# A change to a kernel

A Trainium2 kernel in Tile. Each change is traced through the code before it is run; then its result is given, and at the end why.

## The inputs

From the reference program:

~~~python
D_MODEL = 2048
BATCH = 1
SEQ = 512
DEPTH = 1
CHUNK = 64
D_MIX = D_MODEL
D_HGRN = D_MIX // 2
HGRN_HEAD_DIM = 128
HGRN_HEADS = D_HGRN // HGRN_HEAD_DIM
D_SSM = D_MIX - D_HGRN
SSM_HEAD_DIM = 64
SSM_HEADS = D_SSM // SSM_HEAD_DIM
SSM_GROUPS = 4
SSM_HPG = SSM_HEADS // SSM_GROUPS
SSM_STATE = 128
SSM_CONV = 4
SSM_CONV_DIM = D_SSM + 2 * SSM_GROUPS * SSM_STATE
D_IN_PROJ = 4 * D_HGRN + D_SSM + SSM_CONV_DIM + SSM_HEADS
D_FF = 5632
FFN_CONV = 3
N_MOD = 6
EPS = 1e-6
DT_MIN = 1e-3
DT_MAX = 1e-1
A_MIN = 1.0
A_MAX = 16.0
kernel_name = 'hybrid_hgrn2_ssd_convffn_adaln'
_first_inputs = setup_inputs
_narrow_inputs = setup_inputs
~~~

The reference program's inputs, by name, type and shape:

~~~text
x: float32 [1, 512, 2048]
c: float32 [1, 2048]
w_mod: float32 [1, 2048, 12288]
b_mod: float32 [1, 12288]
norm1_w: float32 [1, 2048]
w_in: float32 [1, 2048, 7184]
hgrn_lb: float32 [2, 1024]
hgrn_gnorm_w: float32 [1, 1024]
ssd_conv_w: float32 [1, 4, 2048]
ssd_conv_b: float32 [1, 2048]
ssd_dt_bias: float32 [1, 16]
ssd_a_log: float32 [1, 16]
ssd_d: float32 [1, 16]
ssd_norm_w: float32 [1, 1024]
w_out: float32 [1, 2048, 2048]
norm2_w: float32 [1, 2048]
ffn_w_up: float32 [1, 2048, 11264]
ffn_conv_w: float32 [1, 3, 11264]
ffn_conv_b: float32 [1, 11264]
ffn_w_down: float32 [1, 5632, 2048]
final_norm_w: float32 [2048]
~~~

## The kernel

This version passes the check below. Parts that the changes do not touch are left out, as marked.

~~~python
from contextlib import ExitStack
import concourse.bass as bass
from concourse import mybir
from concourse._compat import with_exitstack
from concourse.masks import make_identity
F32 = mybir.dt.float32
F32R = mybir.dt.float32r
I8 = mybir.dt.int8
AF = mybir.ActivationFunctionType
ALU = mybir.AluOpType
PSUM = bass.MemoryType.PSUM
P = 128
S = 512
NT = S // P
D = 2048
KT = D // P
DH = 1024
HEADS = 8
GROUPS = 4
HPG = 4
HD = 64
DFF = 5632
NF = DFF // P
EPS = 1e-6
C_Q, C_F, C_V, C_G, C_Z, C_X, C_B, C_C, C_DT = 0, 1024, 2048, 3072, 4096, 5120, 6144, 6656, 7168
SEGMENTS = ((0, 0, 2), (1, 0, 2), (2, 0, 4), (1, 2, 6), (0, 2, 8), (2, 4, 10), (1, 6, 12), (None, 0, 16),
            (2, 10, 16), (0, 8, 16), (1, 12, 16))
LEVELS = (1, 2, 4, 8, 16, 32, 64)
# ... lines 29 to 35 left out
):
    nc = tc.nc
    xd = x.rearrange("b s d -> (b s) d")
    outd = out.rearrange("b s d -> (b s) d")
    wmod, win, wout, wup, wdn = w_mod[0], w_in[0], w_out[0], ffn_w_up[0], ffn_w_down[0]
    cst = ctx.enter_context(tc.tile_pool(name="cst", bufs=1))
    big = ctx.enter_context(tc.tile_pool(name="big", bufs=15))
    wst = ctx.enter_context(tc.tile_pool(name="wst", bufs=5))
    modp = ctx.enter_context(tc.tile_pool(name="modp", bufs=2))
    tmp = ctx.enter_context(tc.tile_pool(name="tmp", bufs=9))
    sml = ctx.enter_context(tc.tile_pool(name="sml", bufs=3))
    psa = ctx.enter_context(tc.tile_pool(name="psa", bufs=6, space=PSUM))
    psm = ctx.enter_context(tc.tile_pool(name="psm", bufs=2, space=PSUM))
    uid = [0]
    def nm(s):
        uid[0] += 1
        return f"{s}_{uid[0]}"
    def E(dtype=F32, name="e", tag="e"):
        return big.tile([P, 2048], dtype, tag=tag, name=nm(name), bufs={"e": 13, "y": 2, "a": 2}[tag])
    def T(name="t", dtype=F32):
        return tmp.tile([P, 512], dtype, tag="t", name=nm(name))
    wide = [0]
    def ACC(name="acc"):
        if wide[0]:
            wide[0] += 1
            if wide[0] % 8 in (0, 1):
                return MIS(name)
        return psa.tile([P, 512], F32, tag="acc", name=nm(name))
    def MIS(name="mis"):
        return psm.tile([P, 512], F32, tag="mis", name=nm(name))
    def SM(cols, name="s"):
        return sml.tile([P, cols], F32, tag=f"s{cols}", name=nm(name))
    def CT(shape, name, dtype=F32):
        return cst.tile(shape, dtype, tag=name, name=name)
    V, A, G, PE = nc.vector, nc.scalar, nc.gpsimd, nc.tensor
    def bc(ap, shape):
        return ap.unsqueeze(len(ap.shape)).broadcast_to(shape)
# ... lines 73 to 92 left out
    V.memset(expo, -0.5)
    def vec_rows(parts, name, q=nc.gpsimd):
        rows = T(name + "r")
        r = 0
        for ap, k in parts:
            q.dma_start(out=rows[r:r + k, 0:P], in_=ap)
            r += k
        return rows, r, name
    def vec_t(rows, n, name):
        ps = MIS()
        PE.transpose(out=ps[:, 0:n], in_=rows[0:n, 0:P], identity=ident[0:n, 0:n])
        t = CT([P, n], name)
        V.tensor_copy(out=t, in_=ps[:, 0:n])
        return t
    def r1(ap):
        return ap.rearrange("o (r p) -> (o r) p", p=P)
    def r2(ap):
        return ap.rearrange("o w (r p) -> (o w r) p", p=P)
    rows_c = vec_rows([(r1(c), KT)], "cT", nc.sync)
    cT = vec_t(*rows_c)
    csig = SM(KT)
    A.activation(out=csig, in_=cT, func=AF.Sigmoid)
    V.tensor_tensor(out=cT, in0=cT, in1=csig, op=ALU.mult)
    def wchunk(dram, k0, nk, pieces):
        raw = wst.tile([P, 2, 512], F32, tag="raw", name=nm("raw"))
        hi = wst.tile([P, 2, 512], F32R, tag="hi", name=nm("whi"), bufs=2)
        lo = wst.tile([P, 2, 512], F32R, tag="lo", name=nm("wlo"), bufs=2)
        o = w = 0
        parts = []
        for c0, n in pieces:
            nc.sync.dma_start(
                out=raw[:, 0:nk, o:o + n],
                in_=dram[k0 * P:(k0 + nk) * P, c0:c0 + n].rearrange("(k p) n -> p k n", p=P))
            if n < P:
                shp = [P, nk, HD // n, n]
                parts.append((hi[:, 0:nk, o:o + HD].rearrange("p k (r n) -> p k r n", n=n),
                              hi[:, 0:nk, o + HD:o + P].rearrange("p k (r n) -> p k r n", n=n),
                              raw[:, 0:nk, o:o + n].unsqueeze(2).broadcast_to(shp)))
            else:
                w = o + n
            o += n
        if w:
            parts.insert(0, (hi[:, 0:nk, 0:w], lo[:, 0:nk, 0:w], raw[:, 0:nk, 0:w]))
        with tc.high_priority(offset=600):
            for h_, l_, r_ in parts:
                A.copy(out=h_, in_=r_)
                V.tensor_tensor(out=l_, in0=r_, in1=h_.bitcast(F32), op=ALU.subtract)
        return hi, lo
    def mm3(ps, lh, ll, rh, rl, first, last):
        PE.matmul(out=ps, lhsT=lh, rhs=rh, start=first, stop=False)
        PE.matmul(out=ps, lhsT=lh, rhs=rl, start=False, stop=False)
        PE.matmul(out=ps, lhsT=ll, rhs=rh, start=False, stop=last)
    modT = CT([P, 80], "modT")
    MCOL = {0: 0, 1: 16, 3: 32, 4: 48, 2: 64}
    def mod_unit(part, j4):
        acc = modp.tile([P, 512], F32, tag="macc", name=nm("macc"))
        c0 = part * D + j4 * 512
        last = None
        for q in range(9):
            if q < 8:
                m = wst.tile([P, 2, 512], F32, tag="raw", name=nm("m"))
                nc.sync.dma_start(out=m, in_=wmod[q * 256:(q + 1) * 256, c0:c0 + 512].rearrange(
                    "(k p) n -> p k n", p=P))
            for k in range(2 if q else 0):
                kt = 2 * q - 2 + k
                if kt == 0:
                    V.tensor_scalar(out=acc, in0=last[:, k, :], scalar1=cT[:, kt:kt + 1], scalar2=None, op0=ALU.mult)
                else:
                    V.scalar_tensor_tensor(out=acc, in0=last[:, k, :], scalar=cT[:, kt:kt + 1], in1=acc,
                                           op0=ALU.mult, op1=ALU.add)
            last = m
            if q < 8:
                yield
        ps = MIS()
        if part == 5:
            PE.matmul(out=ps, lhsT=ones, rhs=acc, start=True, stop=True)
            g = gates[part][:, j4 * 512:(j4 + 1) * 512]
            V.tensor_tensor(out=g, in0=g, in1=ps, op=ALU.add)
        else:
            for i in range(4):
                PE.matmul(out=ps[:, i:i + 1], lhsT=acc[:, i * P:(i + 1) * P], rhs=ones[:, 0:1], start=True, stop=True)
            k = 4 * j4
            o = MCOL[part] + k
            V.tensor_tensor(out=modT[:, o:o + 4], in0=ps[:, 0:4], in1=bT[:, part * 16 + k:part * 16 + k + 4],
                            op=ALU.add)
            if part == 4:
                V.scalar_tensor_tensor(out=modT[:, o:o + 4], in0=modT[:, o:o + 4], scalar=1.0, in1=n2T[:, k:k + 4],
                                       op0=ALU.add, op1=ALU.mult)
        yield
    bg = []
    rate, credit = [0], [0]
    def tick(n=None):
        credit[0] += rate[0] if n is None else n
        while credit[0] >= 1:
            credit[0] -= 1
            while bg:
                if next(bg[0], "end") == "end":
                    bg.pop(0)
                else:
                    break
    def mod_pair(j2):
        acc = modp.tile([P, 512], F32, tag="macc", name=nm("macc"))
        for q in range(8):
            m = wst.tile([P, 2, 512], F32, tag="raw", name=nm("m"))
            for i, part in enumerate((1, 0)):
                c0 = part * D + j2 * 256
                nc.sync.dma_start(out=m[:, :, i * 256:(i + 1) * 256],
                                  in_=wmod[q * 256:(q + 1) * 256, c0:c0 + 256].rearrange("(k p) n -> p k n", p=P))
            for k in range(2):
                kt = 2 * q + k
                if kt == 0:
                    V.tensor_scalar(out=acc, in0=m[:, k, :], scalar1=cT[:, kt:kt + 1], scalar2=None, op0=ALU.mult)
                else:
                    V.scalar_tensor_tensor(out=acc, in0=m[:, k, :], scalar=cT[:, kt:kt + 1], in1=acc,
                                           op0=ALU.mult, op1=ALU.add)
            yield
        with tc.high_priority(offset=3000 if j2 else 0):
            ps = MIS()
            for i in range(4):
                PE.matmul(out=ps[:, i:i + 1], lhsT=acc[:, i * P:(i + 1) * P], rhs=ones[:, 0:1], start=True, stop=True)
            k = 2 * j2
            V.tensor_tensor(out=modT[:, 16 + k:18 + k], in0=ps[:, 0:2], in1=bT[:, 16 + k:18 + k], op=ALU.add)
# ... lines 215 to 220 left out
    def gate_tile(part):
        g = E(name="gate", tag="a")
        nc.scalar.dma_start(out=g, in_=b_mod[0, part * D:(part + 1) * D].partition_broadcast(P))
        gates[part] = g
    def rstd_of(ssq, n, width):
        ms = SM(n, "ms")
        V.tensor_scalar(out=ms, in0=ssq, scalar1=1.0 / width, scalar2=EPS, op0=ALU.mult, op1=ALU.add)
        r = SM(n, "rstd")
        G.tensor_tensor(out=r, in0=ms, in1=expo[:, 0:n], op=ALU.pow)
        return r
    def rstd_bcast(rs):
        ps = MIS()
        for t in range(NT):
            PE.matmul(out=ps[:, t * P:(t + 1) * P], lhsT=rs[:, t:t + 1].broadcast_to([P, P]), rhs=ident,
                      start=True, stop=True)
        return ps
    def transposed_one(src, dst, k0, t, evac, ps, n=4):
        for j in range(n):
            PE.transpose(out=ps[:, j * P:(j + 1) * P], in_=src[:, (k0 + j) * P:(k0 + j + 1) * P], identity=ident)
        o = dst.rearrange("p (j s) -> p j s", j=4)[:, k0 % 4:k0 % 4 + n, t * P:(t + 1) * P]
        i = ps[:, 0:n * P].rearrange("p (j s) -> p j s", j=n)
        if evac % 2:
            A.copy(out=o, in_=i)
        else:
            V.tensor_copy(out=o, in_=i)
    def modulate(src, kt, rb, a, sh, hi, lo):
        t = T("hm")
        V.scalar_tensor_tensor(out=t, in0=src, scalar=a, in1=rb, op0=ALU.mult, op1=ALU.mult)
        A.activation(out=hi, in_=t, func=AF.Identity, bias=sh)
        V.scalar_tensor_tensor(out=lo, in0=t, scalar=sh, in1=hi.bitcast(F32), op0=ALU.add, op1=ALU.subtract)
    xs_ = [E(name="x") for _ in range(NT)]
    xT = [E(name="xT", tag="a" if q == 3 else "e") for q in range(4)]
    def x_load(t):
        nc.sync.dma_start(out=xs_[t], in_=xd[t * P:(t + 1) * P, :])
    xr = {}
    def x_rstd(t):
        ssq = SM(1, "ssq")
        A.activation(out=xbc[t].rearrange("p b s -> p (b s)"), in_=xs_[t], func=AF.Square, accum_out=ssq)
        ms = SM(1, "ms")
        xr[t] = r = SM(1, "rstd")
        A.activation(out=ms, in_=ssq, func=AF.Copy, scale=1.0 / D, bias=EPS)
        G.tensor_tensor(out=r, in0=ms, in1=expo[:, 0:1], op=ALU.pow)
    def x_norm(t):
        A.activation(out=xs_[t], in_=xs_[t], func=AF.Copy, scale=xr[t])
        for q in range(4):
            transposed_one(xs_[t], xT[q], 4 * q, t, q < 3, ACC())
    hhi = [None] * KT
    hlo = [None] * KT
    htiles = {}
    def h_slot(kt):
        q, j = divmod(kt, 4)
        if j == 0:
            htiles[q] = (E(F32R, "hhi"), E(F32R, "hlo"))
        hi, lo = htiles[q]
        hhi[kt], hlo[kt] = hi[:, j * 512:(j + 1) * 512], lo[:, j * 512:(j + 1) * 512]
    def make_h1(kt):
        h_slot(kt)
        src = xT[kt // 4][:, (kt % 4) * 512:(kt % 4 + 1) * 512]
        t = T("hm")
        A.activation(out=t, in_=src, func=AF.Identity, scale=modT[:, 16 + kt:17 + kt], bias=modT[:, kt:kt + 1])
        A.copy(out=hhi[kt], in_=t)
        V.tensor_tensor(out=hlo[kt], in0=t, in1=hhi[kt].bitcast(F32), op=ALU.subtract)
    def make_h2(kt, src, rb):
        h_slot(kt)
        modulate(src, kt, rb, modT[:, 48 + kt:49 + kt], modT[:, 32 + kt:33 + kt], hhi[kt], hlo[kt])
    ytile = []
    def yv(t):
        return ytile[t // 2].rearrange("p (t f) -> p t f", t=2)[:, t % 2, :]
    xbc = {}
    def ssd_block(ps, g, which):
        ch = {0: 2 * g, 1: 2 * g + 1, 2: 8 + g, 3: 12 + g}[which]
        y = T("cy")
        A.activation(out=y, in_=ps, func=AF.Identity, scale=cwT[:, 48 + ch:49 + ch], bias=cbT[:, ch:ch + 1])
        for k in (1, 2, 3):
            V.scalar_tensor_tensor(out=y[:, k:], in0=ps[:, :S - k], scalar=cwT[:, (3 - k) * 16 + ch:(3 - k) * 16 + ch + 1],
                                   in1=y[:, k:], op0=ALU.mult, op1=ALU.add)
        A.activation(out=xbc[g][:, which, :], in_=y, func=AF.Silu)
    drm = ctx.enter_context(tc.tile_pool(name="drm", bufs=1, space=bass.MemoryType.DRAM))
    acrow = drm.tile([64, P], F32, tag="acrow", name="acrow")
    dtt = CT([P, 64], "dtt")
    dta = CT([P, 64], "dta")
    negb = CT([P, 16, 4, 2], "negb")
    e3 = CT([P, 3, 64], "e3")
    def ssd_dt(src):
        pt = MIS()
        for t in range(NT):
            PE.transpose(out=pt[:, t * P:(t + 1) * P], in_=src[:, t * P:(t + 1) * P], identity=ident)
        xb, e, z, z2, p = (T(s_)[:, 0:64] for s_ in ("xb", "en", "zz", "z2", "pp"))
        def c4(t_):
            return t_.rearrange("p (c h) -> p c h", c=4)
        V.tensor_tensor(out=c4(xb), in0=c4(pt)[:, :, 0:16], in1=dtb.unsqueeze(1).broadcast_to([P, 4, 16]), op=ALU.add)
        V.tensor_tensor(out=c4(xb), in0=c4(pt)[:, :, 64:80], in1=c4(xb), op=ALU.add)
        V.scalar_tensor_tensor(out=e, in0=xb, scalar=-1.0, in1=xb, op0=ALU.mult, op1=ALU.min)
        A.activation(out=e, in_=e, func=AF.Exp)
# ... lines 315 to 323 left out
        V.scalar_tensor_tensor(out=dtt, in0=p, scalar=2.0, in1=xb, op0=ALU.mult, op1=ALU.add)
        V.tensor_tensor(out=c4(dta), in0=c4(dtt), in1=an.unsqueeze(1).broadcast_to([P, 4, 16]), op=ALU.mult)
        pc = MIS()
        for i, m in enumerate((tri, suf, ones, tri64, l1m)):
            PE.matmul(out=pc[:, i * 64:(i + 1) * 64], lhsT=m, rhs=dta, start=True, stop=True)
        A.activation(out=e3.rearrange("p a b -> p (a b)"), in_=pc[:, 0:192], func=AF.Exp)
        V.tensor_scalar(out=negb[:, :, :, 0].rearrange("p h c -> p c h"),
                        in0=pc[:, 192:256].rearrange("p (c h) -> p c h", h=16),
                        scalar1=-1.0, scalar2=None, op0=ALU.mult)
        V.tensor_copy(out=negb[:, :, :, 1].rearrange("p h c -> p c h"),
                      in_=pc[:, 256:320].rearrange("p (c h) -> p c h", h=16))
        pr = MIS()
        PE.matmul(out=pr[0:64, 0:P], lhsT=dta, rhs=tri64, start=True, stop=True)
        ar = T("acr")
        V.tensor_copy(out=ar[0:64, 0:P], in_=pr[0:64, 0:P])
        nc.gpsimd.dma_start(out=acrow, in_=ar[0:64, 0:P])
    def ssd_mix(g):
        xb = xbc[g]
        eac = e3[:, 0, :].rearrange("p (c h) -> p c h", h=16)
        dec = e3[:, 1, :].rearrange("p (c h) -> p c h", h=16)
        cdb = e3[:, 2, :].rearrange("p (c h) -> p c h", h=16)
        dt3 = dtt.rearrange("p (c h) -> p c h", h=16)
        hs = slice(4 * g, 4 * g + 4)
        if not ytile:
            ytile.extend([E(name="y", tag="y"), E(name="y", tag="y")])
        ea = E(name="xdt", tag="a")
        xdt = ea[:, 0:1024].rearrange("p (c f) -> p c f", c=4)
        xdec = ea[:, 1024:2048].rearrange("p (c f) -> p c f", c=4)
        def ycols(cp):
            return ytile[cp].rearrange("p (t f) -> p t f", t=2)[:, :, g * 256:(g + 1) * 256]
        def h4(ap):
            return ap.rearrange("p c (h f) -> p c h f", h=4)
        ps = MIS()
        for t in range(NT):
            PE.matmul(out=ps[:, t * P:(t + 1) * P], lhsT=xb[:, 2, t * P:(t + 1) * P],
                      rhs=xb[:, 3, t * P:(t + 1) * P], start=True, stop=True)
            yield 0
        cbm = T("cbm")
        V.tensor_tensor(out=cbm.rearrange("p (c t) -> p c t", c=4), in0=ps.rearrange("p (c t) -> p c t", c=4),
                        in1=tri.unsqueeze(1).broadcast_to([P, 4, P]), op=ALU.mult)
        mt = {}
        def decay(h):
            hh = 4 * g + h
            m = mt[h] = T("mm")
            nc.gpsimd.dma_start(out=m.rearrange("p (c t) -> p c t", c=4),
                                in_=acrow.rearrange("(c h) t -> h c t", h=16)[hh].partition_broadcast(P))
            m8 = m.rearrange("p (a t) -> p a t", a=8)
            V.tensor_tensor(out=m8, in0=m8, in1=bc(negb[:, hh, :, :].rearrange("p c b -> p (c b)"), [P, 8, 64]),
                            op=ALU.add)
            V.tensor_scalar(out=m, in0=m, scalar1=0.0, scalar2=None, op0=ALU.min)
            A.activation(out=m, in_=m, func=AF.Exp)
            V.tensor_tensor(out=m, in0=m, in1=cbm, op=ALU.mult)
        decay(0)
        for cp in range(2):
            ps = MIS()
            for cc in range(2):
                for b in range(2):
                    t = 2 * cp + cc
                    PE.transpose(out=ps[:, cc * 256 + b * P:cc * 256 + (b + 1) * P], in_=xb[:, b, t * P:(t + 1) * P],
                                 identity=ident)
                    yield 0
            xv = ps.rearrange("p (c h f) -> p c h f", c=2, h=4)
            shp = [P, 2, 4, HD]
# ... lines 387 to 392 left out
        ps = MIS()
        for t in range(NT):
            PE.transpose(out=ps[:, t * P:(t + 1) * P], in_=xb[:, 2, t * P:(t + 1) * P], identity=ident)
            yield 0
        A.copy(out=bt, in_=ps.rearrange("p (c f) -> p c f", c=4))
        yield 3
        hst = []
        pst = None
        for cch in range(3):
            if cch % 2 == 0:
                pst = MIS()
            pc = pst[:, (cch % 2) * 256:(cch % 2 + 1) * 256]
            PE.matmul(out=pc, lhsT=bt[:, cch, :], rhs=xdec[:, cch, :], start=True, stop=True)
            yield 0
            hn = xb[:, cch // 2, (cch % 2) * 256:(cch % 2 + 1) * 256]
            if cch == 0:
                V.tensor_copy(out=hn, in_=pc)
            else:
                V.tensor_tensor(out=hn.rearrange("p (h f) -> p h f", h=4), in0=hst[-1].rearrange("p (h f) -> p h f", h=4),
                                in1=bc(cdb[:, cch, hs], [P, 4, HD]), op=ALU.mult)
                V.tensor_tensor(out=hn, in0=hn, in1=pc, op=ALU.add)
            hst.append(hn)
        for h in range(4):
            if h < 3:
                decay(h + 1)
            ps = MIS()
            for cch in range(4):
                PE.matmul(out=ps[:, cch * HD:(cch + 1) * HD], lhsT=mt[h][:, cch * P:(cch + 1) * P],
                          rhs=xdt[:, cch, h * HD:(h + 1) * HD], start=True, stop=True)
                yield 0
            for cp in range(2):
                yh = ycols(cp)[:, :, h * HD:(h + 1) * HD]
                V.tensor_tensor(out=yh, in0=yh, in1=ps[:, cp * 128:(cp + 1) * 128].rearrange("p (t f) -> p t f", t=2),
                                op=ALU.add)
            if h < 3:
                ps = MIS()
                cch = h + 1
                PE.matmul(out=ps[:, 0:256], lhsT=xb[:, 3, cch * P:(cch + 1) * P], rhs=hst[h], start=True, stop=True)
                t = T("yo")[:, 0:256]
                V.tensor_tensor(out=t.rearrange("p (h f) -> p h f", h=4),
# ... lines 433 to 435 left out
                V.tensor_tensor(out=yo, in0=yo, in1=t, op=ALU.add)
                yield 0
    otile = []
    vtiles = {}
    orstd = CT([P, 8, 4], "orstd")
    def ov(t):
        return otile[t // 2].rearrange("p (t f) -> p t f", t=2)[:, t % 2, :]
    def slot(cch):
        return slice((cch % 2 * 2 + cch // 2) * P, (cch % 2 * 2 + cch // 2 + 1) * P)
    def in_slots(dst, src):
        d = dst.rearrange("p (e c s) -> p e c s", e=2, c=2)
        i = src.rearrange("p (c e s) -> p c e s", e=2, c=2)
        return ((d[:, 0, :, :], i[:, :, 0, :]), (d[:, 1, :, ::-1], i[:, :, 1, :]))
    def halves(t, lv, second, inner=None, base=0, pairs=2):
        a = t[:, 0:S]
        es = S // 2 - lv if second else S // 2 + lv
        inner = [1, lv] if inner is None else inner
        dims = [list(a.ap[0]), [es, 2], [2 * lv, pairs * P // (2 * lv)]] + [inner]
        return bass.AP(tensor=a.tensor, offset=a.offset + base + (lv if second else 0), ap=dims)
    def hgrn_f(ps, h, f, k):
        for o, i in in_slots(f, ps):
            A.activation(out=o, in_=i, func=AF.Sigmoid)
        V.tensor_scalar(out=f, in0=f, scalar1=omlT[:, h:h + 1], scalar2=lbT[:, h:h + 1], op0=ALU.mult, op1=ALU.add)
        for o, i in in_slots(k, ps):
            A.activation(out=o, in_=i, func=AF.Sigmoid, scale=-1.0)
        V.tensor_scalar(out=k, in0=k, scalar1=omlT[:, h:h + 1], scalar2=None, op0=ALU.mult)
    def hgrn_q(ps):
        q = T("q")
        for o, i in in_slots(q, ps):
            A.activation(out=o, in_=i, func=AF.Sigmoid)
        for o, i in in_slots(q, ps):
            V.tensor_tensor(out=o, in0=o, in1=i, op=ALU.mult)
        return q
    def hgrn_mix(h, f, k, q):
        vt = vtiles[h // 4].rearrange("p (c n) -> p c n", c=4)[:, :, (h % 4) * P:(h % 4 + 1) * P]
        ps = MIS()
        for cch in range(4):
            sl = slice(cch * P, (cch + 1) * P)
            PE.matmul(out=ps[:, sl], lhsT=k[:, sl], rhs=q[:, sl], start=True, stop=True)
            yield 0
        att = T("att")
        V.tensor_tensor(out=att.rearrange("p (c t) -> p c t", c=4), in0=ps.rearrange("p (c t) -> p c t", c=4),
                        in1=ident.unsqueeze(1).broadcast_to([P, 4, P]), op=ALU.mult)
        V.tensor_tensor(out=q, in0=q, in1=f, op=ALU.mult)
        yield 2
        for lv in LEVELS:
            kk = T("kk")[:, 0:256]
            A.copy(out=kk.rearrange("p (b e j) -> p e b j", e=2, j=lv), in_=halves(k, lv, False))
            ps = MIS()
            for pr in range(2):
                o = ps[:, 0:256].rearrange("p (e c b j) -> p e c b j", e=2, c=2, j=lv)[:, :, pr, :, :]
                PE.matmul(out=o, lhsT=kk[:, pr * P:(pr + 1) * P], rhs=halves(q, lv, True, base=pr * P, pairs=1),
                          start=True, stop=True)
                if pr == 0:
                    yield 0
            q2, k1 = halves(q, lv, True), halves(k, lv, False)
            V.tensor_tensor(out=k1, in0=k1, in1=halves(f, lv, True, inner=[0, lv]), op=ALU.mult)
            V.tensor_tensor(out=q2, in0=q2, in1=halves(f, lv, False, inner=[0, lv]), op=ALU.mult)
            V.copy_predicated(out=halves(att, lv, True), mask=lmask[lv].rearrange("p (e b j) -> p e b j", e=2, j=lv),
                              data=ps[:, 0:256].rearrange("p (e b j) -> p e b j", e=2, j=lv))
            fb = f.rearrange("p (e b two j) -> p e b two j", e=2, two=2, j=lv)
            V.tensor_tensor(out=fb[:, :, :, 0, 0], in0=fb[:, :, :, 0, 0], in1=fb[:, :, :, 1, 0], op=ALU.mult)
            yield 3
        kt_ = T("Kt")[:, 0:3 * P]
        ps = MIS()
        for cch in range(3):
            PE.transpose(out=ps[:, cch * P:(cch + 1) * P], in_=k[:, slot(cch)], identity=ident)
            yield 0
        A.copy(out=kt_, in_=ps[:, 0:3 * P])
        yield 1
        ps = MIS()
        for cch in range(3):
            sl = slice(cch * P, (cch + 1) * P)
            PE.matmul(out=ps[:, sl], lhsT=kt_[:, sl], rhs=vt[:, cch, :], start=True, stop=True)
            yield 0
        st = T("st")
        V.tensor_copy(out=st[:, 0:P], in_=ps[:, 0:P])
        for cch in (1, 2):
            V.scalar_tensor_tensor(out=st[:, cch * P:(cch + 1) * P], in0=st[:, (cch - 1) * P:cch * P],
                                   scalar=f[:, slot(cch).start:slot(cch).start + 1], in1=ps[:, cch * P:(cch + 1) * P],
                                   op0=ALU.mult, op1=ALU.add)
        fwd = T("fwd")
        for n, o in enumerate((att, q)):
            A.copy(out=fwd[:, n * 256:(n + 1) * 256].rearrange("p (c s) -> p c s", c=2),
                   in_=o[:, 256:512].rearrange("p (c s) -> p c s", c=2)[:, :, ::-1])
        def tokens(o, n, cch):
            return fwd[:, n * 256 + cch // 2 * P:n * 256 + (cch // 2 + 1) * P] if cch % 2 else o[:, slot(cch)]
        yield 1
        po = MIS()
        for cch in range(4):
            sl = slice(cch * P, (cch + 1) * P)
            PE.matmul(out=po[:, sl], lhsT=tokens(att, 0, cch), rhs=vt[:, cch, :], start=True, stop=(cch == 0))
            yield 0
            if cch > 0:
                PE.matmul(out=po[:, sl], lhsT=tokens(q, 1, cch), rhs=st[:, (cch - 1) * P:cch * P], start=False, stop=True)
                yield 0
        if not otile:
            otile.extend([E(name="o"), E(name="o")])
        for cp in range(2):
            A.copy(out=otile[cp].rearrange("p (t f) -> p t f", t=2)[:, :, h * P:(h + 1) * P],
                   in_=po[:, cp * 256:(cp + 1) * 256].rearrange("p (t f) -> p t f", t=2))
        sq = SM(4, "osq")
        for cch in range(4):
# ... lines 539 to 542 left out
    def flip_v(grp):
        for t in (1, 3):
            v = vtiles[grp][:, t * 512:(t + 1) * 512]
            ps = MIS()
            PE.matmul(out=ps, lhsT=flip, rhs=v, start=True, stop=True)
            A.copy(out=v, in_=ps)
            yield 0
    active, waiting = [], []
    def small(n=1):
        for g_ in active:
            g_[1] -= 1
        for _ in range(n):
            while len(active) < 2 and waiting:
                active.append([waiting.pop(0), 0])
            for g_ in active:
                if g_[1] <= 0:
                    active.remove(g_)
                    w = next(g_[0], None)
                    if w is not None:
                        g_[1] = w
                        active.append(g_)
                    break
    def drain():
        while active or waiting:
            small()
    def feat_group(pieces, blocks, chunk_src=win, kts=range(0, KT, 2), accs=None, span=(0, KT),
                   rhs=None, kk_in=False):
        accs = accs or [ACC() for _ in blocks]
        rh, rl = rhs or (hhi, hlo)
        for k0 in kts:
            hi, lo = wchunk(chunk_src, k0, 2, pieces)
            tick()
            nb = len(blocks)
            for it in range(2 * nb):
                kk, b = (it % 2, it // 2) if kk_in else divmod(it, nb)
                kt = k0 + kk
                a_, b_ = accs[b], blocks[b]
                lh, ll = hi[:, kk, b_], lo[:, kk, b_]
                if pieces[0][1] < P:
                    PE.matmul(out=a_, lhsT=lh, rhs=rh[kt], start=kt == span[0], stop=False)
                    PE.matmul(out=a_, lhsT=lh, rhs=rl[kt], start=False, stop=kt == span[1] - 1)
                else:
                    mm3(a_, lh, ll, rh[kt], rl[kt], kt == span[0], kt == span[1] - 1)
                small()
        return accs
    def tok_group(dram, c0, lhi, llo, order, w=512, before=None, kk_in=False):
        accs = [ACC()[:, 0:w] for _ in range(NT)]
        n = len(order)
        for i in range(0, n, 2):
            if before:
                before(order[i])
            hi, lo = wchunk(dram, order[i], 2, [(c0, w)])
            tick()
            for it in range(2 * NT):
                kk, t = (it % 2, it // 2) if kk_in else divmod(it, NT)
                kt = order[i] + kk
                ts = slice(t * P, (t + 1) * P)
                mm3(accs[t], lhi[kt][:, ts], llo[kt][:, ts], hi[:, kk, 0:w], lo[:, kk, 0:w],
                    i + kk == 0, i + kk == n - 1)
                small()
        return accs
    def bl(i):
        return slice(i * P, (i + 1) * P)
    lmask = {}
    def level_masks():
        one8 = tmp.tile([P, 256], I8, tag="t", name="one8")
# ... lines 609 to 632 left out
    def advance(p, q=8):
        while steps and steps[0] <= (p, q):
            next(gens[steps.pop(0)[0]], None)
    for t in range(NT):
        x_load(t)
    rows_1 = vec_rows([(r1(b_mod), 96), (r1(norm1_w), 16), (r1(norm2_w), 16)], "p1", nc.sync)
    for t in range(NT):
        x_rstd(t)
        x_norm(t)
# ... lines 642 to 650 left out
    def v_group(grp):
        accs = tok_group(win, C_V + 512 * grp, hhi, hlo, list(range(KT)), before=lambda kt: advance(*divmod(9 + 2 * kt + 45, 9)) if not grp else None)
        vt = E(name="v")
        vtiles[grp] = vt
        for t in range(NT):
            A.copy(out=vt[:, t * 512:(t + 1) * 512], in_=accs[t])
    for st, k0, k1 in SEGMENTS:
        if k0 == 2 and st == 1:
# ... lines 659 to 673 left out
            rows_h = T("ph")[:, 0:48]
            for i, ap in enumerate((ssd_dt_bias, ssd_a_log, ssd_d)):
                nc.gpsimd.dma_start(out=rows_h[:, 16 * i:16 * i + 16], in_=ap[0].partition_broadcast(P))
            dtb, an, dskip = (CT([P, 16], s_) for s_ in ("dtb", "an", "dskip"))
            V.tensor_copy(out=dtb, in_=rows_h[:, 0:16])
# ... lines 679 to 684 left out
        accs = [[ACC() for _ in b] for _, b in sets[st]]
        for ka in range(k0, k1, 2):
            advance(ka // 2)
            for (pieces, blocks), ac in zip(sets[st], accs):
                feat_group(pieces, [bl(i) for i in range(len(blocks))], kts=[ka], accs=ac, span=(k0, k1))
            n_piece += 1
            tgt = n_piece * 7 // 2
            advance(*divmod(9 + tgt, 9))
        for (_, blocks), ac in zip(sets[st], accs):
            for b_, a_ in zip(blocks, ac):
                src, d_ = (a_, dtraw) if b_ is None else (a_, xbc[b_[0]][:, b_[1], :])
                if st not in seen:
                    A.copy(out=d_, in_=src)
                else:
                    V.tensor_tensor(out=d_, in0=d_, in1=src, op=ALU.add)
                if k1 == KT and b_ is not None:
                    ssd_block(d_, *b_)
        if k1 == KT and st == 2:
            ssd_dt(dtraw)
        seen.add(st)
    for g in (0, 3, 2, 1):
        waiting.append(ssd_mix(g))
    v_group(1)
    bg.extend(mod_unit(4, j) for j in range(4))
    for pr in range(4):
        h0 = 2 * pr
        rate[0] = 0.5
        accs = feat_group([(C_F + P * h0, 256), (C_Q + P * h0, 256)], [bl(i) for i in range(4)])
        if pr % 2 == 0:
            waiting.append(flip_v(pr // 2))
        fkt = E(name="FK", tag="a").rearrange("p (a s) -> p a s", a=4)
        for i in range(2):
            f_, k_ = fkt[:, 2 * i, :], fkt[:, 2 * i + 1, :]
            hgrn_f(accs[i], h0 + i, f_, k_)
            waiting.append(hgrn_mix(h0 + i, f_, k_, hgrn_q(accs[2 + i])))
    bg.extend([mod_unit(2, j) for j in range(4)] + [mod_unit(3, j) for j in range(4)])
    rate[0] = 1.5
    for j in range(2):
        accs = tok_group(win, C_Z + 512 * j, hhi, hlo, list(range(KT)))
        ysq = SM(8, "ysq")
        for t in range(NT):
            sg = T("zs")
            A.activation(out=sg, in_=accs[t], func=AF.Silu)
            yo = yv(t)[:, j * 512:(j + 1) * 512]
            V.tensor_tensor(out=yo, in0=yo, in1=sg, op=ALU.mult)
            for i in range(2):
                A.activation(out=sg[:, 0:256], in_=yo[:, i * 256:(i + 1) * 256], func=AF.Square,
                             accum_out=ysq[:, 2 * t + i:2 * t + i + 1])
        r = rstd_of(ysq, 8, 256)
        for t in range(NT):
            yo = yv(t)[:, j * 512:(j + 1) * 512]
            for i in range(2):
                V.tensor_scalar(out=yo[:, i * 256:(i + 1) * 256], in0=yo[:, i * 256:(i + 1) * 256],
                                scalar1=r[:, 2 * t + i:2 * t + i + 1], scalar2=None, op0=ALU.mult)
    mhi, mlo = [None] * KT, [None] * KT
    mt_ = {}
    def make_mix(kt):
        q, j = divmod(kt, 4)
        if q not in mt_:
            mt_[q] = (E(F32R, "mhi"), E(F32R, "mlo"))
        hi, lo = mt_[q][0][:, j * 512:(j + 1) * 512], mt_[q][1][:, j * 512:(j + 1) * 512]
        mhi[kt], mlo[kt] = hi, lo
        src, col, w = (ov, kt, gnT[:, kt:kt + 1]) if kt < 8 else (yv, kt - 8, snT[:, kt - 8:kt - 7])
        ps = MIS()
        for t in range(NT):
            PE.transpose(out=ps[:, t * P:(t + 1) * P], in_=src(t)[:, col * P:(col + 1) * P], identity=ident)
        A.activation(out=hi, in_=ps, func=AF.Copy, scale=w)
        V.scalar_tensor_tensor(out=lo, in0=ps, scalar=w, in1=hi.bitcast(F32), op0=ALU.mult, op1=ALU.subtract)
    for j in range(2):
        accs = tok_group(win, C_G + 512 * j, hhi, hlo, list(range(KT)))
        if j:
            drain()
        for kt in range(8 + 4 * j, 12 + 4 * j):
            make_mix(kt)
        for t in range(NT):
            sg = T("gs")
            A.activation(out=sg, in_=accs[t], func=AF.Silu)
            for i in range(4):
                h = 4 * j + i
                o = ov(t)[:, h * P:(h + 1) * P]
                V.scalar_tensor_tensor(out=o, in0=o, scalar=orstd[:, h, t:t + 1], in1=sg[:, i * P:(i + 1) * P],
                                       op0=ALU.mult, op1=ALU.mult)
    order = list(range(8, 16)) + list(range(0, 8))
    for kt in range(8):
        make_mix(kt)
    x1 = []
    for t in range(NT):
        x1t = E(name="x1")
        nc.sync.dma_start(out=x1t, in_=xd[t * P:(t + 1) * P, :])
        x1.append(x1t)
    x1T = []
    for q in range(4):
        x1T.append(E(name="x1T", tag=("y", "y", "a", "e")[q]))
    ssq2 = E(name="ssq2", tag="a")[:, 0:512]
    def x1f(kt):
        return x1T[kt // 4][:, (kt % 4) * 512:(kt % 4 + 1) * 512]
    def turn_x(kt):
        ps = MIS()
        for t in range(NT):
            PE.transpose(out=ps[:, t * P:(t + 1) * P], in_=x1[t][:, kt * P:(kt + 1) * P], identity=ident)
            yield 0
        A.copy(out=x1f(kt), in_=ps)
    def turn_x1(q, t, bank):
        ps = bank()
        for j in range(4):
            PE.transpose(out=ps[:, j * P:(j + 1) * P], in_=x1f(4 * q + j)[:, t * P:(t + 1) * P], identity=ident)
            yield 0
        A.copy(out=x1[t][:, q * 512:(q + 1) * 512], in_=ps)
    waiting.extend(turn_x(kt) for kt in range(KT))
    for n in range(4):
        accs = feat_group([(512 * n, 512)], [bl(i) for i in range(4)], chunk_src=wout, kts=order[::2], span=(8, 8),
                          rhs=(mhi, mlo), kk_in=True)
        with tc.high_priority(offset=2000 if n == 3 else 0):
            for i in range(4):
                kt = 4 * n + i
                V.scalar_tensor_tensor(out=x1f(kt), in0=accs[i], scalar=modT[:, 64 + kt:65 + kt], in1=x1f(kt),
                                       op0=ALU.mult, op1=ALU.add)
                if kt == 0:
                    A.activation(out=ssq2, in_=x1f(kt), func=AF.Square)
                else:
                    sq = T("sq")
                    A.activation(out=sq, in_=x1f(kt), func=AF.Square)
                    V.tensor_tensor(out=ssq2, in0=ssq2, in1=sq, op=ALU.add)
        if n == 0:
            waiting.extend(turn_x1(0, t, MIS) for t in range(NT))
        if n == 2:
            drain()
    tick(99)
    with tc.high_priority(offset=2000):
        ps = MIS()
        for t in range(NT):
            PE.matmul(out=ps[:, t:t + 1], lhsT=ssq2[:, t * P:(t + 1) * P], rhs=ones[:, 0:1], start=True, stop=True)
        ssqs = SM(4, "ssq")
        V.tensor_copy(out=ssqs, in_=ps[:, 0:4])
        rb = rstd_bcast(rstd_of(ssqs, 4, D))
    for q in range(1, 4):
        for t in range(NT):
            for _ in turn_x1(q, t, ACC):
                pass
    for kt in range(KT):
        make_h2(kt, x1T[kt // 4][:, (kt % 4) * 512:(kt % 4 + 1) * 512], rb)
    fcw = CT([P, 3 * 2 * NF], "fcw")
    fcb = CT([P, 2 * NF], "fcb")
# ... lines 828 to 839 left out
    gate_tile(5)
    bg.extend(mod_unit(5, j) for j in range(4))
    rate[0] = 0.5
    wide[0] = 1
    ahi, alo = [None] * NF, [None] * NF
    def conv3(ps, ch):
        y = T("fy")
        A.activation(out=y, in_=ps, func=AF.Identity, scale=fcw[:, 4 * NF + ch:4 * NF + ch + 1], bias=fcb[:, ch:ch + 1])
        V.scalar_tensor_tensor(out=y[:, 1:], in0=ps[:, :S - 1], scalar=fcw[:, 2 * NF + ch:2 * NF + ch + 1], in1=y[:, 1:],
                               op0=ALU.mult, op1=ALU.add)
        V.scalar_tensor_tensor(out=y[:, 2:], in0=ps[:, :S - 2], scalar=fcw[:, ch:ch + 1], in1=y[:, 2:],
                               op0=ALU.mult, op1=ALU.add)
        return y
    def up(u):
        f0 = 2 * u
        accs = feat_group([(f0 * P, 256), (DFF + f0 * P, 256)], [bl(0), bl(2), bl(1), bl(3)], chunk_src=wup, kk_in=True)
        unit = E(F32R, "act", tag=("y", "y", "a")[u % 3])
        for i in range(2):
# ... lines 858 to 862 left out
            ahi[f], alo[f] = unit[:, i * 512:(i + 1) * 512], unit[:, 1024 + i * 512:1024 + (i + 1) * 512]
            A.copy(out=ahi[f], in_=yg)
            V.tensor_tensor(out=alo[f], in0=yg, in1=ahi[f].bitcast(F32), op=ALU.subtract)
    def down(p):
        for q in range(4):
            accs = tok_group(wdn, q * 512, ahi, alo, list(range(4 * p, 4 * p + 4)), kk_in=True)
            cs = slice(q * 512, (q + 1) * 512)
            for t in range(NT):
                m = T("g2")
                V.tensor_tensor(out=m, in0=accs[t], in1=gates[5][:, cs], op=ALU.mult)
                V.tensor_tensor(out=x1[t][:, cs], in0=x1[t][:, cs], in1=m, op=ALU.add)
    def down_last(p):
        whi, wlo = [], []
        for q in range(4):
            whi.append(E(F32R, "dhi").rearrange("p (k n) -> p k n", k=4))
            wlo.append(E(F32R, "dlo").rearrange("p (k n) -> p k n", k=4))
            for h in range(2):
                raw = wst.tile([P, 2, 512], F32, tag="raw", name=nm("raw"))
# ... lines 881 to 917 left out
    NP = NF // 4
# ... lines 919 to 929 left out
_INS = ['x', 'c', 'w_mod', 'b_mod', 'norm1_w', 'w_in', 'hgrn_lb', 'hgrn_gnorm_w', 'ssd_conv_w', 'ssd_conv_b',
        'ssd_dt_bias', 'ssd_a_log', 'ssd_d', 'ssd_norm_w', 'w_out', 'norm2_w', 'ffn_w_up', 'ffn_conv_w',
        'ffn_conv_b', 'ffn_w_down', 'final_norm_w']
_OUTS = [((1, 512, 2048), 'float32')]
def kernel(**inputs):
# ... lines 935 to 940 left out
    for name in _INS:
        a = _np.ascontiguousarray(inputs[name])
        arrays[f"in_{name}_dram"] = a
        args.append(nc.dram_tensor(f"in_{name}_dram", a.shape, mybir.dt.from_np(a.dtype), kind="ExternalInput").ap())
    for i, (shape, dtype) in enumerate(_OUTS):
        import numpy as np
        args.append(nc.dram_tensor(f"out_{i}_dram", shape, mybir.dt.from_np(np.dtype(dtype)), kind="ExternalOutput").ap())
# ... lines 948 to 952 left out
~~~

## The check

Each version is built for the chip and then run in the instruction-level simulator with its race detector on. The run must end, and the outputs must be finite and agree with the reference within bounds. A version can fail by a data race, a semaphore race, a deadlock, NaN or inf, wrong values, a read of memory that it has not written, or a refusal by the build. The simulator fills memory that was never written with NaN and refuses most reads of bytes that still belong to an earlier tile. Tile gives a tile its slot at its first write; tiles of one tag take their slots in the order in which the code first writes them, while other ready work may be reordered; a deadlock over slots is found when the kernel is built.

## Change 1, to the kernel above

~~~diff
--- before.py
+++ after.py
@@ -161,8 +161,7 @@
                     V.scalar_tensor_tensor(out=acc, in0=last[:, k, :], scalar=cT[:, kt:kt + 1], in1=acc,
                                            op0=ALU.mult, op1=ALU.add)
             last = m
-            if q < 8:
-                yield
+            yield
         ps = MIS()
         if part == 5:
             PE.matmul(out=ps, lhsT=ones, rhs=acc, start=True, stop=True)
@@ -296,7 +295,7 @@
                                    in1=y[:, k:], op0=ALU.mult, op1=ALU.add)
         A.activation(out=xbc[g][:, which, :], in_=y, func=AF.Silu)
     drm = ctx.enter_context(tc.tile_pool(name="drm", bufs=1, space=bass.MemoryType.DRAM))
-    acrow = drm.tile([64, P], F32, tag="acrow", name="acrow")
+    acrow = drm.tile([16, S], F32, tag="acrow", name="acrow")
     dtt = CT([P, 64], "dtt")
     dta = CT([P, 64], "dta")
     negb = CT([P, 16, 4, 2], "negb")
@@ -336,7 +335,7 @@
         PE.matmul(out=pr[0:64, 0:P], lhsT=dta, rhs=tri64, start=True, stop=True)
         ar = T("acr")
         V.tensor_copy(out=ar[0:64, 0:P], in_=pr[0:64, 0:P])
-        nc.gpsimd.dma_start(out=acrow, in_=ar[0:64, 0:P])
+        nc.gpsimd.dma_start(out=acrow.rearrange("h (c t) -> c h t", c=4), in_=ar[0:64, 0:P])
     def ssd_mix(g):
         xb = xbc[g]
         eac = e3[:, 0, :].rearrange("p (c h) -> p c h", h=16)
@@ -365,8 +364,7 @@
         def decay(h):
             hh = 4 * g + h
             m = mt[h] = T("mm")
-            nc.gpsimd.dma_start(out=m.rearrange("p (c t) -> p c t", c=4),
-                                in_=acrow.rearrange("(c h) t -> h c t", h=16)[hh].partition_broadcast(P))
+            nc.scalar.dma_start(out=m, in_=acrow[hh].partition_broadcast(P))
             m8 = m.rearrange("p (a t) -> p a t", a=8)
             V.tensor_tensor(out=m8, in0=m8, in1=bc(negb[:, hh, :, :].rearrange("p c b -> p (c b)"), [P, 8, 64]),
                             op=ALU.add)
@@ -496,6 +494,12 @@
             fb = f.rearrange("p (e b two j) -> p e b two j", e=2, two=2, j=lv)
             V.tensor_tensor(out=fb[:, :, :, 0, 0], in0=fb[:, :, :, 0, 0], in1=fb[:, :, :, 1, 0], op=ALU.mult)
             yield 3
+        fwd = T("fwd")
+        for n, o in enumerate((att, q)):
+            A.copy(out=fwd[:, n * 256:(n + 1) * 256].rearrange("p (c s) -> p c s", c=2),
+                   in_=o[:, 256:512].rearrange("p (c s) -> p c s", c=2)[:, :, ::-1])
+        def tokens(o, n, cch):
+            return fwd[:, n * 256 + cch // 2 * P:n * 256 + (cch // 2 + 1) * P] if cch % 2 else o[:, slot(cch)]
         kt_ = T("Kt")[:, 0:3 * P]
         ps = MIS()
         for cch in range(3):
@@ -514,12 +518,6 @@
             V.scalar_tensor_tensor(out=st[:, cch * P:(cch + 1) * P], in0=st[:, (cch - 1) * P:cch * P],
                                    scalar=f[:, slot(cch).start:slot(cch).start + 1], in1=ps[:, cch * P:(cch + 1) * P],
                                    op0=ALU.mult, op1=ALU.add)
-        fwd = T("fwd")
-        for n, o in enumerate((att, q)):
-            A.copy(out=fwd[:, n * 256:(n + 1) * 256].rearrange("p (c s) -> p c s", c=2),
-                   in_=o[:, 256:512].rearrange("p (c s) -> p c s", c=2)[:, :, ::-1])
-        def tokens(o, n, cch):
-            return fwd[:, n * 256 + cch // 2 * P:n * 256 + (cch // 2 + 1) * P] if cch % 2 else o[:, slot(cch)]
         yield 1
         po = MIS()
         for cch in range(4):
@@ -566,10 +564,12 @@
         while active or waiting:
             small()
     def feat_group(pieces, blocks, chunk_src=win, kts=range(0, KT, 2), accs=None, span=(0, KT),
-                   rhs=None, kk_in=False):
+                   rhs=None, kk_in=False, before=None):
         accs = accs or [ACC() for _ in blocks]
         rh, rl = rhs or (hhi, hlo)
         for k0 in kts:
+            if before:
+                before(k0)
             hi, lo = wchunk(chunk_src, k0, 2, pieces)
             tick()
             nb = len(blocks)
@@ -741,21 +741,26 @@
     def make_mix(kt):
         q, j = divmod(kt, 4)
         if q not in mt_:
-            mt_[q] = (E(F32R, "mhi"), E(F32R, "mlo"))
+            mt_[q] = (E(F32R, "mhi", "a" if q == 3 else "e"), E(F32R, "mlo", "a" if q == 3 else "e"))
         hi, lo = mt_[q][0][:, j * 512:(j + 1) * 512], mt_[q][1][:, j * 512:(j + 1) * 512]
         mhi[kt], mlo[kt] = hi, lo
         src, col, w = (ov, kt, gnT[:, kt:kt + 1]) if kt < 8 else (yv, kt - 8, snT[:, kt - 8:kt - 7])
         ps = MIS()
         for t in range(NT):
             PE.transpose(out=ps[:, t * P:(t + 1) * P], in_=src(t)[:, col * P:(col + 1) * P], identity=ident)
+            yield 0
         A.activation(out=hi, in_=ps, func=AF.Copy, scale=w)
         V.scalar_tensor_tensor(out=lo, in0=ps, scalar=w, in1=hi.bitcast(F32), op0=ALU.mult, op1=ALU.subtract)
+        made.add(kt)
+    made = set()
+    def need_mix(kt):
+        while not {kt, kt + 1} <= made:
+            small()
     for j in range(2):
         accs = tok_group(win, C_G + 512 * j, hhi, hlo, list(range(KT)))
-        if j:
+        if j == 0:
             drain()
-        for kt in range(8 + 4 * j, 12 + 4 * j):
-            make_mix(kt)
+            waiting.extend(make_mix(kt) for kt in range(8, 16))
         for t in range(NT):
             sg = T("gs")
             A.activation(out=sg, in_=accs[t], func=AF.Silu)
@@ -765,17 +770,22 @@
                 V.scalar_tensor_tensor(out=o, in0=o, scalar=orstd[:, h, t:t + 1], in1=sg[:, i * P:(i + 1) * P],
                                        op0=ALU.mult, op1=ALU.mult)
     order = list(range(8, 16)) + list(range(0, 8))
-    for kt in range(8):
-        make_mix(kt)
-    x1 = []
-    for t in range(NT):
-        x1t = E(name="x1")
-        nc.sync.dma_start(out=x1t, in_=xd[t * P:(t + 1) * P, :])
-        x1.append(x1t)
-    x1T = []
-    for q in range(4):
-        x1T.append(E(name="x1T", tag=("y", "y", "a", "e")[q]))
-    ssq2 = E(name="ssq2", tag="a")[:, 0:512]
+    waiting.extend(make_mix(kt) for kt in range(8))
+    x1, x1T = [], []
+    def before_out(kt):
+        need_mix(kt)
+        if len(made) == KT and not x1:
+            for t in range(NT):
+                x1t = E(name="x1")
+                nc.sync.dma_start(out=x1t, in_=xd[t * P:(t + 1) * P, :])
+                x1.append(x1t)
+            x1T.extend(E(name="x1T", tag=tag) for tag in ("y", "y", "e", "e"))
+            waiting.append(pause(16))
+            waiting.extend(turn_x(kt_) for kt_ in range(KT))
+    def pause(n):
+        for _ in range(n):
+            yield 0
+    sq2 = []
     def x1f(kt):
         return x1T[kt // 4][:, (kt % 4) * 512:(kt % 4 + 1) * 512]
     def turn_x(kt):
@@ -790,10 +800,12 @@
             PE.transpose(out=ps[:, j * P:(j + 1) * P], in_=x1f(4 * q + j)[:, t * P:(t + 1) * P], identity=ident)
             yield 0
         A.copy(out=x1[t][:, q * 512:(q + 1) * 512], in_=ps)
-    waiting.extend(turn_x(kt) for kt in range(KT))
     for n in range(4):
         accs = feat_group([(512 * n, 512)], [bl(i) for i in range(4)], chunk_src=wout, kts=order[::2], span=(8, 8),
-                          rhs=(mhi, mlo), kk_in=True)
+                          rhs=(mhi, mlo), kk_in=True, before=before_out)
+        if not sq2:
+            sq2.append(E(name="ssq2")[:, 0:512])
+        ssq2 = sq2[0]
         with tc.high_priority(offset=2000 if n == 3 else 0):
             for i in range(4):
                 kt = 4 * n + i
~~~

### Trace

1. Hunks in order.
 - `mod_unit`: a `yield` also at q=8; one more step per unit.
 - `acrow`: DRAM tile [64,128] becomes [16,512]; its write goes through a rearranged view and `decay` reads one row on the scalar queue.
 - `hgrn_mix`: `fwd` (tag "t") is written before `Kt` instead of after `st`.
 - `feat_group`: new `before` hook.
 - `make_mix`: becomes a generator with `made`; q=3 pair moves to tag "a"; `need_mix` steps it; `drain()` moves to j=0.
 - Output projection: `x1`, `x1T` are made inside `before_out`; `pause(16)` is queued before the `turn_x` generators; `x1T[2]` and `ssq2` move from "a" to "e".

2. `mod_unit`. A unit needed 9 non-final steps and now needs 10; `tick` passes "end" without cost. Is modT ready for its first reader? Credits by the end of n=0: 16 (pairs) + 24 (C_Z) + 24 (C_G) + 12 = 76. Units 4,0..3 take 40 and unit (2,0) ends at 50, so columns 64..67 are written. For n=3, 112 credits exceed the 80 needed. `tick(99)` covers the part 3 units (120 against 211). The part 5 units meet a loop in omitted lines 919 to 929, so that count cannot be formed.

3. `acrow`. Row c*16+h of `ar` goes to view index [c,h], which is acrow[h, c*128:]. `acrow[hh]` then has 512 values in c, t order, the layout that `m` had. Sizes are 64*128 = 4*16*128 = 8192. The destination view has three dims and the source two; the Trainium skill does not say whether the builder wants equal ranks, and the verdict is not rested on it. The partition side is dim 0 of `ar`, which is legal. The DRAM tile is tracked by Tile, so the scalar-queue read waits on the gpsimd write. The data mapping closes.

4. `fwd` earlier. It reads `att` and `q` after the last level's `copy_predicated` and multiply, their last writers in the generator. `Kt` reads only `k`. Tag "t" has 9 slots: a generator holds att, q, fwd, Kt at that point, four tiles, and att, q, fwd, st later, again four, since Kt's matmuls come before st's first write. The peak per generator is unchanged, but it lasts longer. The total across interleaved generators depends on omitted parts of `ssd_mix` and `hgrn_mix` and cannot be formed.

5. Tag "a" (2 slots). Does the q=3 pair find room? The FK tiles end with `hgrn_mix`, all finished by `drain()` at j=0 before make_mix(12) can write. `gate_tile(5)` comes after the last wout matmul. This closes.

6. Tag "e" (13 slots). At make_mix(8): h 8, otile 2, new pair 2 = 12, with v ended by the drain. In the projection: three mix pairs 6, x1 4, x1T 2, ssq2 1 = 13, with otile released by make_mix(7). At `make_h2`: x1 4, x1T[3] 1, h2 8 = 13 for q=3, since x1T[2] was last read at kt=11. The sum fits exactly.

7. `need_mix`: can it loop for ever? Each `make_mix` has four yields, and its fifth `next` runs `made.add(kt)`. In C_G j=1, `tok_group` calls `small()` 8*8 = 64 times; eight generators need 40. Thus 8..15 are made. The loop closes.

8. Now the trips of n=0. Before it, `waiting` holds make_mix(0..7), 40 steps. `feat_group` makes 8 `small()` calls per chunk. Calls made before each hook: k0=8: 0; 10: 8; 12: 16; 14: 24; 0: 32; 2: 40; 4: 48; 6: 56.
 At k0=0, 32 steps have finished at least kt 0 and 1. At k0=2, all 40 steps are done, so `len(made) == KT` holds and `before_out` loads x1 and queues `pause(16)`, then turn_x(0..15).

9. How many `turn_x` finish before n=0 ends? Chunks k0=2, 4, 6 remain: 24 `small()` calls. `while len(active) < 2 and waiting` gives active = [pause, turn_x(0)]. Each call takes the first eligible entry, removes it and appends it to the end, so the two alternate. When turn_x(0) ends, the next call refills with turn_x(1) behind pause.
 Twenty-four calls give pause 12 and turn_x 12. A `turn_x` needs 5: four transposes with `yield 0`, then `A.copy(out=x1f(kt), in_=ps)`. Twelve steps complete turn_x(0) and turn_x(1) and two steps of turn_x(2). Pause has not ended, as it has 16 yields.

10. Is there a line that forces turn_x(2) and (3)? After n=0's `feat_group` comes only the `ssq2` creation, then the loop over i in 0..3. `drain()` runs only under `if n == 2`, and `before_out` calls only `need_mix`. So for kt=2 the code issues
 `V.scalar_tensor_tensor(out=x1f(kt), in0=accs[i], ..., in1=x1f(kt), ...)`
 while x1f(2), columns 1024..1535 of x1T[0], has no earlier writer. kt=3 is the same. Tile tracks dependencies in issue order, so the later `turn_x` copy cannot become a producer.

11. What bytes are read? x1T[0] has tag "y", with first write in turn_x(0)'s copy, and takes a slot that `ytile` held. Columns 1024..2047 of it have not been written as x1T and still hold `y` data. The simulator refuses that read. In the old text the turn_x generators were queued before n=0 and had 64 calls against 20 needed. Had the run gone on, turn_x(2) would later overwrite x1f(2) with bare x and lose the projection sum.

12. Weighing: the read of x1f(2) and x1f(3) is fixed by Python counts, so it happens on every schedule. A slot deadlock over "t" and a DMA shape refusal are possible but unsupported by printed lines. The wrong sums come after the bad read. The forecast is a read of bytes still belonging to an earlier tile.

Verdict before the run: it reads memory that it has not written, or goes out of bounds (chance of passing: 4 in 100).

### Result

The version read memory that it had not written, or went out of bounds.

~~~text
RuntimeError: Attempt to read data for sbuf tensor x1T_1146_6793 (id: 875) accessed memory that's potentially conflicting with
  - y_419_2465 (line 54, id: 351)
~~~

## Trying a fix

Steps 8 to 11 found this: the message's `x1T_1146_6793` (id 875) is x1T[0], whose unwritten half still belongs to `y_419_2465` (line 54, id 351). Each epilogue needs its own four `turn_x` finished; a guard there supplies that at every n and keeps `pause(16)`.

~~~diff
--- before.py
+++ after.py
@@ -787,4 +787,8 @@
             yield 0
     sq2 = []
+    turned = set()
+    def need_turn(n):
+        while not set(range(4 * n, 4 * n + 4)) <= turned:
+            small()
     def x1f(kt):
         return x1T[kt // 4][:, (kt % 4) * 512:(kt % 4 + 1) * 512]
@@ -795,4 +799,5 @@
             yield 0
         A.copy(out=x1f(kt), in_=ps)
+        turned.add(kt)
     def turn_x1(q, t, bank):
         ps = bank()
@@ -804,4 +809,5 @@
         accs = feat_group([(512 * n, 512)], [bl(i) for i in range(4)], chunk_src=wout, kts=order[::2], span=(8, 8),
                           rhs=(mhi, mlo), kk_in=True, before=before_out)
+        need_turn(n)
         if not sq2:
             sq2.append(E(name="ssq2")[:, 0:512])
~~~

At n=0 the guard steps the queue until turn_x(2) and turn_x(3) have copied, so all of x1T[0] has its writer before the read. It must end, since the generators are queued at k0=2. Later groups have 64 calls for the rest, and tag "e" still sums to 13. The risk is what the first fault hid: the part 5 units now take 40 steps instead of 36, and the omitted lines decide whether gates[5] is complete before `down` reads it. Chance of passing: 82 in 100.

The patched version passed the check.

The pass confirms that the guard supplies the missing order, and this cures the fault. It steps the queue only at n=0, 16 calls by the printed counts, and those steps are then no longer issued between the matmuls of n=1. By the same counts, queuing the `turn_x` generators without `pause(16)` would also put the copies before the read, 24 calls for 20 steps; this was not run. The change's hunks were not tested alone. The part 5 count rests on left-out lines, and the patched version was not run on a chip.

## Why change 1 failed

The deciding rule is that Tile takes dependencies in the order in which the code issues the instructions, so a copy issued later cannot produce for an earlier read. The original queued `turn_x` before n=0, with 64 calls against 20, so its place in the queue did what no line demanded. A chip would be harmed (not run): stale bytes enter the sum, then turn_x(2) and turn_x(3) overwrite it with bare x.

The trace in hindsight. The forecast was right. Steps 8 and 9 decided it, with step 10 showing that nothing forces turn_x(2) or turn_x(3). The recount agrees: 24 calls, 12 pause steps, two finished `turn_x`; 76 credits by the end of n=0; 13 "e" slots.

Step 4's total of "t" slots rested on left-out lines, as did step 2's part 5 count. The read error came from a built program, so the feared "t" deadlock and the `acrow` shape refusal did not occur. The patched version leaves the `acrow`, `fwd`, "a" tag, `before_out` and `pause(16)` changes in place and passes the check. The overwrite that step 11 adds is a consequence of the same late `turn_x`, and the patched version does not have it.

To carry over. When generators that write a tile are queued later, or behind a delay, in a step-driven schedule, count the steps left before the first read. Either they suffice for every writer of the bytes read, or a loop must force those writers to finish.
